# A change to a kernel

A Trainium2 kernel in raw Bass. Each change is traced through the code before it is run; then its result is given, and at the end why.

## The inputs

From the reference program:

~~~python
D_MODEL = 1024
BATCH = 1
SEQ = 1024
DEPTH = 1
N_META = 16
SSM_WIDTH = 1024
SSM_GROUP = 16
SSM_GROUPS = SSM_WIDTH // SSM_GROUP
SSM_STATE = 64
DT_MIN = 1e-3
DT_MAX = 1e-1
HGRN_WIDTH = 1024
HGRN_HEAD_DIM = 128
HGRN_HEADS = HGRN_WIDTH // HGRN_HEAD_DIM
HGRN_CHUNK = 16
D_FF = 2816
CONV_WIDTH = 3
EPS = 1e-6
IN_COLS = SSM_WIDTH + 4 * HGRN_WIDTH + 2 * D_MODEL
DEPTH_2 = 2
GRID_W = 64
CTX_LEN = 256
POOL_WINDOWS = (2, 4, 8, 16)
POOL_GROUPS = len(POOL_WINDOWS)
POOL_GROUP_DIM = D_MODEL // 8
POOL_WIDTH = POOL_GROUPS * POOL_GROUP_DIM
SGU_HEADS = 4
SGU_HEAD_DIM = D_MODEL // 8
SGU_WIDTH = SGU_HEADS * SGU_HEAD_DIM
CHUNK = 128
AB_IN = 2 * POOL_WIDTH + 3 * SGU_WIDTH
AB_MIX = POOL_WIDTH + SGU_WIDTH
FNET_HEADS = 4
FNET_HEAD_DIM = D_MODEL // 8
FNET_WIDTH = FNET_HEADS * FNET_HEAD_DIM
MLA_HEADS = 8
QK_NOPE = 64
QK_ROPE = 32
V_DIM = 64
Q_LORA = D_MODEL // 4
KV_LORA = D_MODEL // 8
MLA_WIDTH = MLA_HEADS * V_DIM
CD_MIX = FNET_WIDTH + MLA_WIDTH
Q_BLOCK = 128
def setup_inputs(seed=0):
    out = dict(first_inputs(seed))
    for name, value in second_inputs(seed + 1).items():
        if name != "x":
            out[name + "_2"] = value
    return out
def setup_inputs(seed=0):
    import zlib
    import numpy as np
    out = dict(_drawn_inputs(seed))
    spreads = {}
    factors = {'mix_norm_g': 3.55,
     'ssm_lambda_re': 64.0,
     'ssm_lambda_im': 3.138,
     'ssm_log_dt': 3.21,
     'ssm_b_re': 4.493,
     'ssm_b_im': 4.443,
     'ssm_c_re': 4.468,
     'ssm_c_im': 4.458,
     'hgrn_norm_g': 8.0,
     'ffn_norm_g': 4.077,
     'conv_b': 7.816,
     'final_norm_g': 2.891,
     'ctx_2': 8.0,
     'c_ctx_2': 8.0,
     'ab_b_mod_2': 8.0,
     'ab_pool_scale_2': 8.0,
     'ab_sgu_b_2': 8.0,
     'ab_ln_b_2': 5.548,
     'cd_b_mod_2': 8.0,
     'cd_q_norm_2': 8.0,
     'cd_kv_norm_2': 8.0,
     'cd_w_q_up_2': 8.0,
     'cd_w_kv_up_2': 4.381,
     'cd_ln_b_2': 5.703,
     'cd_fnet_w_2': 2.93}
    for name, (base, spread) in spreads.items():
        noise = np.random.default_rng([zlib.crc32(name.encode()), seed]).standard_normal(out[name].shape)
        drawn = base * np.exp(spread * noise) if base else spread * noise
        out[name] = __import__('jax').numpy.asarray(drawn.astype(out[name].dtype))
    for name, factor in factors.items():
        out[name] = (out[name] * factor).astype(out[name].dtype)
    return out
~~~

## The kernel

This version passes the check below. Parts that the changes do not touch are left out, as marked.

~~~python
from contextlib import ExitStack, contextmanager
import numpy as np
import concourse.bass as bass
from concourse import mybir
F32 = mybir.dt.float32
F32R = mybir.dt.float32r
ACT = mybir.ActivationFunctionType
ALU = mybir.AluOpType
AX = mybir.AxisListType
P = 128
D = 1024
# ... lines 12 to 17 stand in the diff
NCH = T1 // TAU
NPAIR = G // 2
HH = 8
CH = 32
NC = T1 // CH
# ... lines 23 to 28 left out
NH, NOPE, ROPE, VD = 8, 64, 32, 64
QL, KVL = 256, 128
class Halves:
    def __init__(self, first, second):
        self.parts, self.half = (first, second), first.shape[1]
    def __getitem__(self, key):
# ... lines 35 to 49 stand in the diff
    def __enter__(self):
        return self
    def sb(self, name, shape, dt=F32):
        return self.ctx.enter_context(self.nc.sbuf_tensor(f"{self.name}_{name}", list(shape), dt))
    def ps(self, name, shape, dt=F32):
        return self.ctx.enter_context(self.nc.psum_tensor(f"{self.name}_{name}", list(shape), dt))
    def sem(self, name):
        s = self.nc.alloc_semaphore(f"{self.name}_{name}")
        self.sems.append(s)
        return s
# ... lines 60 to 64 left out
class Chain:
    def __init__(self, eng, sem, n=0):
        self.eng, self.sem, self.n = eng, sem, n
    def inc(self, ins):
        ins.then_inc(self.sem, 1)
        self.n = self.n + 1
        return self.n
    def do(self, ins):
        self.eng.wait_ge(self.sem, self.inc(ins))
    @contextmanager
    def loop(self, trips, per):
        base = self.n
        with self.eng.Fori(0, trips) as i:
# ... lines 78 to 95 stand in the diff
        places = stage or [ph.sb(f"wstage{j}", (P, kt * P)) for j in range(2)]
        stage = [s[:, 0:kt * P] for s in places]
        early = 16 if warm else 0
# ... lines 99 to 106 stand in the diff
        high_ready, low_ready = ph.sem("high_ready"), ph.sem("low_ready")
        psum_full, psum_free = ph.sem("psum_full"), ph.sem("psum_free")
        out_ready = ph.sem("out_ready")
        act_step, dve_step = ph.sem("act_step"), ph.sem("dve_step")
# ... lines 111 to 117 stand in the diff
        half = mt // 2
        ns = len(sides)
        with nc.Block() as block:
            @block.sync
            def _(sp):
                def load(m, j, i):
# ... lines 124 to 134 stand in the diff
                    load_sides(j, j)
                if half > 1:
                    with sp.Fori(0, half - 1) as i:
                        for j in range(2):
                            sp.wait_ge(low_ready, 2 * i + j + 1)
                            load(2 * i + j + 2, j, i)
                        for j in range(2 if ns or store is not None else 0):
# ... lines 142 to 144 left out
                if following is not None:
                    for j in range(2):
                        sp.wait_ge(low_ready, mt - 1 + j)
                        k = following.shape[-1]
                        sp.dma_start(places[j][:, 0:k], following[j]).then_inc(w_landed[j], 16)
                for j in range(2):
                    put(mt - 2 + j, j)
                if following is not None:
                    for j in range(2):
                        sp.wait_ge(w_landed[j], 16 * (half + 1) - early)
                if store is not None:
                    for j in range(2):
                        sp.wait_ge(out_stored[j], 16 * half)
            @block.tensor
            def _(pe):
                with pe.Fori(0, half) as i:
# ... lines 161 to 167 stand in the diff
                def high(m, j, i):
                    if not (warm and isinstance(i, int) and i == 0):
                        act.wait_ge(w_landed[j], 16 * (i + 1) - early)
                    act.activation(wh[j][:, :], stage[j], ACT.Copy).then_inc(high_ready, 1)
                def one(m, j, i):
                    act.wait_ge(psum_full, m + 1)
# ... lines 174 to 176 left out
                if half > 1:
                    with ch.loop(half - 1, int(2 * steps[0])) as i:
# ... lines 179 to 184 left out
            def _(dve):
                ch = Chain(dve, dve_step)
                def low(m, j, i):
                    dve.wait_ge(high_ready, m + 1)
                    dve.tensor_tensor(wl[j][:, :], stage[j], wh[j][:, :].bitcast(F32),
                                      ALU.subtract).then_inc(low_ready, 1)
                def one(m, j, i):
                    dve.wait_ge(psum_full, m + 1)
                    if store is not None and i is not None:
# ... lines 194 to 199 stand in the diff
                    dve.wait_ge(psum_full, j + 1)
                    dve_epi(dve, j, j, 0, ch)
                    if half > 1:
                        low(j + 2, j, 1)
                if half > 2:
                    base = ch.n
                    with dve.Fori(1, half - 1) as i:
                        ch.n = base + (i - 1) * int(2 * steps[1])
# ... lines 208 to 210 left out
                    ch.n = base + (half - 2) * int(2 * steps[1])
                if half > 1:
                    for j in range(2):
                        one(mt - 2 + j, j, half - 1)
            if extra is not None:
                extra(block, e)
# ... lines 217 to 223 stand in the diff
        with nc.Block() as block:
# ... lines 225 to 237 stand in the diff
    act.activation(out, out, ACT.Exp, scale=-0.5).then_inc(sem, 1)
def prepare_input(nc, c, x_in, x, acc):
    with Phase(nc, "pre") as ph:
        t = [ph.sb(f"t{j}", (P, T1)) for j in range(2)]
        s = [ph.sb(f"s{j}", (P, T1)) for j in range(2)]
        v = ph.sb("v", (P, T1))
        landed = [ph.sem(f"landed{j}") for j in range(2)]
        squared, used, step = ph.sem("squared"), ph.sem("used"), ph.sem("step")
        with nc.Block() as block:
            @block.sync
            def _(sp):
                for m in range(DT):
                    if m >= 2:
                        sp.wait_ge(used, m - 1)
                    sp.dma_start(t[m % 2][:, :], x_in[m]).then_inc(landed[m % 2], 16)
            @block.scalar
            def _(act):
                for m in range(DT):
                    act.wait_ge(landed[m % 2], 16 * (m // 2 + 1))
                    if m >= 2:
                        act.wait_ge(used, m - 1)
                    act.activation(s[m % 2][:, :], t[m % 2][:, :], ACT.Square).then_inc(squared, 1)
            @block.vector
            def _(dve):
                ch = Chain(dve, step)
                for m in range(DT):
                    dve.wait_ge(landed[m % 2], 16 * (m // 2 + 1))
                    ch.do(dve.tensor_scalar(v[:, :], t[m % 2][:, :], c["mix_g"][:, m:m + 1], None, ALU.mult))
                    ch.do(split(dve, ch, x[0][:, m, :], x[1][:, m, :], v[:, :]))
                    dve.wait_ge(squared, m + 1)
                    if m == 0:
                        ins = dve.tensor_copy(acc[:, :], s[0][:, :])
                    else:
                        ins = dve.tensor_tensor(acc[:, :], acc[:, :], s[m % 2][:, :], ALU.add)
                    ins.then_inc(used, 1)
                    dve.wait_ge(used, m + 1)
def epi_scale_store(scale):
    def epi(e):
# ... lines 276 to 286 stand in the diff
        return act, dve
    return epi, (0, 1)
def epi_gate(add):
    def epi(e):
        gate = [e.ph.sb(f"gate{j}", (P, e.n)) for j in range(2)]
        gate_ready = e.ph.sem("gate_ready")
        def act(eng, m, j, i, ch):
            eng.wait_ge(e.side_landed[0][j], 16 * (i + 1))
# ... lines 295 to 309 stand in the diff
def epi_glu(x):
    def epi(e):
        gate = [e.ph.sb(f"gate{j}", (P, e.n)) for j in range(2)]
        gate_ready = e.ph.sem("gate_ready")
        def act(eng, m, j, i, ch):
            eng.activation(sview(gate[j][:, :], e.n), pview(e.ps[j], e.n), ACT.Sigmoid).then_inc(gate_ready, 1)
        def dve(eng, m, j, i, ch):
            eng.wait_ge(gate_ready, m + 1)
# ... lines 318 to 324 stand in the diff
def epi_residual_norm(x, g, acc):
    def epi(e):
        sq = [e.ph.sb(f"sq{j}", (P, e.n)) for j in range(2)]
        v = e.ph.sb("v", (P, e.n))
# ... lines 329 to 349 stand in the diff
class Order:
    def __init__(self, *names):
        self.names = names
    def at(self, i, name):
        return i * len(self.names) + self.names.index(name) + 1
def hgrn(nc, c, t, pin, x, mod):
    MT = 6 * DT
    MS, MB = MT // HH, 4
# ... lines 358 to 362 left out
    AB = Order("k_rows", "silu", "square", "raw", "log_square", "root")
    PF = Order("v_turned", "scores")
    PB = Order("k_turned", "out", "norm")
    with Phase(nc, "hgrn") as ph:
# ... lines 367 to 372 left out
        raw, square, root = w("raw"), w("square"), w("root")
        gx, warm = w("gx", NC), w("warm", 1)
        cond, mb, mw = ph.sb("cond", (P, DT, 2)), w("mod_bias", MT), [w(f"mod_w{j}", DT * P) for j in range(MB)]
        vt = ph.sb("vt", (P, 9, P))
        kt = ph.sb("kt", (P, 8, 4, P))
# ... lines 378 to 385 left out
        landed = {n: ph.sem(f"{n}_landed") for n in "qfvo"}
# ... lines 387 to 389 left out
        kv_full, kv_used, zeroed = ph.sem("kv_full"), ph.sem("kv_used"), ph.sem("zeroed")
        cond_in, cond_ready, mod_step = ph.sem("cond_in"), ph.sem("cond_ready"), ph.sem("mod_step")
        mod_in, mod_used = [ph.sem(f"mod_w_in{j}") for j in range(MB)], ph.sem("mod_w_used")
        def steps(eng, step):
# ... lines 394 to 398 left out
        with nc.Block() as block:
            @block.sync
            def _(sp):
                def load(n, buf, sec, h):
                    sp.dma_start(buf[:, :], pin[h + sec * DT]).then_inc(landed[n], 16)
# ... lines 404 to 425 left out
                sp.dma_start(mb[:, :], t["b_mod"]).then_inc(cond_in, 16)
# ... lines 427 to 442 left out
            def _(act):
                def gate(h):
                    act.wait_ge(landed["f"], 16 * (h + 1))
# ... lines 446 to 449 left out
                def exponentials(h, j):
                    act.wait_ge(vf, VF.at(h, "g_b"))
                    act.activation(e1[:, :], fp[:, :], ACT.Exp).then_inc(af, 1)
                    act.activation(e2[:, :], fp[:, :], ACT.Exp, scale=-1.0).then_inc(af, 1)
# ... lines 454 to 458 left out
                def k_rows(h):
                    act.wait_ge(pb, PB.at(h, "k_turned"))
                    for u in range(2):
                        r = CH * u
                        ins = act.activation(kt[r:r + CH, :, u, :],
                                             flat[r:r + CH, 0:1024].rearrange("p (b x) -> p b x", x=P), ACT.Copy)
                    ins.then_inc(ab, 1)
                def step(h, j, last):
# ... lines 467 to 471 left out
                    act.wait_ge(landed["o"], 16 * (h + 1))
# ... lines 473 to 476 left out
                    act.activation(square[:, :], po[:, 0:T1], ACT.Square).then_inc(ab, 1)
                    act.activation(raw[:, :], po[:, 0:T1], ACT.Copy).then_inc(ab, 1)
# ... lines 479 to 493 left out
            def _(pe):
                def turn_v(h):
                    pe.wait_ge(landed["v"], 16 * (h + 1))
# ... lines 497 to 516 left out
                def step(h, j, last):
# ... lines 518 to 548 left out
                    pe.wait_ge(ab, AB.at(h, "raw"))
# ... lines 550 to 638 left out
        landed = [ph.sem(f"landed{j}") for j in range(2)]
# ... lines 640 to 672 left out
def s5(nc, c, t, pin, up, yc):
    NP, NQ = NPAIR, 8
    with Phase(nc, "s5") as outer:
# ... lines 676 to 682 left out
        with Phase(nc, "s5w") as ph:
# ... lines 684 to 700 left out
            landed, step, sc = ph.sem("landed"), ph.sem("vector_step"), ph.sem("scalar_step")
            zeroed, w_ready, ker_ready = ph.sem("zeroed"), ph.sem("w_ready"), ph.sem("kernel_ready")
# ... lines 703 to 709 left out
            with nc.Block() as block:
# ... lines 711 to 762 left out
                def _(dve):
# ... lines 764 to 846 left out
                    dve.memset(toep[:, :, :, :], 0.0).then_inc(zeroed, 1)
                    dve.wait_ge(zeroed, 3)
                    dve.sem_inc(zeroed, 1)
                    for n in range(8):
# ... lines 851 to 855 left out
                        ins.then_inc(made_even, 1)
# ... lines 857 to 887 left out
        with Phase(nc, "s5m") as ph:
# ... lines 889 to 895 left out
            step, zeroed = ph.sem("vector_step"), ph.sem("zeroed")
# ... lines 897 to 902 left out
            with nc.Block() as block:
                @block.sync
                def _(sp):
                    for n in range(rounds):
                        for par in range(2):
                            sp.wait_ge(gelu, NT * (2 * n + par + 1))
# ... lines 909 to 968 left out
                def _(dve):
                    ch = Chain(dve, step)
                    tt = dve.tensor_tensor
                    def turns(n):
# ... lines 973 to 981 left out
                        while k < NCH - 1:
                            m = min(k, NCH - 1 - k)
                            s = slice(1, m + 1)
                            d = slice(k + 1, k + 1 + m)
# ... lines 986 to 992 left out
                            ch.do(tt(wi[:, :, d], u, v, ALU.add))
                            k *= 2
                    def turned_back(n):
                        for trip, (a, b) in enumerate(trips):
                            f = NT * n + trip
# ... lines 998 to 1000 left out
                            s = slice(a, b)
# ... lines 1002 to 1009 left out
                            ch.do(tt(er[:, s, :], t1[:, s, :], t2[:, s, :], ALU.add))
                    def states_of(n):
                        wr, wi = w_re[n % 2], w_im[n % 2]
                        for e in (er, ei):
                            flat = e[:, :, :].rearrange("p a c -> p (a c)")
                            ch.do(dve.tensor_tensor_scan(flat, dec[:, :, :].rearrange("p a c -> p (a c)"), flat, 0.0,
                                                         ALU.mult, ALU.add))
                        w = slice(0, NCH - 1)
                        ch.inc(tt(t1[:, :, w], er[:, :, w], wr[:, :, w], ALU.mult))
                        ch.do(tt(t2[:, :, w], ei[:, :, w], wi[:, :, w], ALU.mult))
                        if n:
                            dve.wait_ge(y_full, 2 * NT * n)
# ... lines 1022 to 1024 left out
                        ch.do(tt(si[:, :, 1:], t1[:, :, w], t2[:, :, w], ALU.add))
                        dve.sem_inc(states, 1)
                    dve.memset(sr[:, :, 0:1], 0.0).then_inc(zeroed, 1)
                    dve.memset(si[:, :, 0:1], 0.0).then_inc(zeroed, 1)
                    dve.wait_ge(zeroed, 2)
                    for n in range(rounds):
                        turns(n)
                        turned_back(n)
# ... lines 1033 to 1063 stand in the diff
def epi_residual():
    def epi(e):
        def act(eng, m, j, i, ch):
# ... lines 1067 to 1073 stand in the diff
        return act, dve
    return epi, (0, 1)
def epi_gated_residual(mod, n):
    def epi(e):
        scaled = [e.ph.sb(f"scaled{j}", (P, n)) for j in range(2)]
        scaled_ready = e.ph.sem("scaled_ready")
        def act(eng, m, j, i, ch):
            eng.wait_ge(e.side_landed[0][j], 16 * (i + 1))
            eng.activation(scaled[j][:, :], e.side[0][j][:, :], ACT.Copy, scale=ALPHA).then_inc(scaled_ready, 1)
        def dve(eng, m, j, i, ch):
            eng.wait_ge(scaled_ready, m + 1)
            for s, (a, b) in enumerate(((0, SEQ), (SEQ, n))[:1 if n == SEQ else 2]):
                ins = eng.scalar_tensor_tensor(out=e.out[j][:, a:b], in0=e.ps[j][:, a:b],
                                               scalar=mod[:, bass.ds(m + 2 * DT, 1), s],
                                               in1=scaled[j][:, a:b], op0=ALU.mult, op1=ALU.add)
                ch.do(ins)
# ... lines 1090 to 1092 left out
    return epi, (0, 1 if n == SEQ else 2)
def modulate(act, sem, done, mod, m, x, v, h, n):
    for s, (a, b) in enumerate(((0, SEQ), (SEQ, n))):
        act.activation(h[:, a:b], v[:, a:b], ACT.Identity, bias=mod[:, m, s:s + 1],
                       scale=mod[:, DT + m, s:s + 1]).then_inc(sem, 1)
    act.wait_ge(sem, done + 2)
    act.activation(x[0][:, m, :], h[:, :], ACT.Copy).then_inc(sem, 1)
def finish_first(nc, c, hd, ctx, x1, rms, mod, x):
    with Phase(nc, "finish") as ph:
        NB = 4
# ... lines 1103 to 1105 left out
        landed = [ph.sem(f"landed{j}") for j in range(NB)]
        stored = [ph.sem(f"stored{j}") for j in range(NB)]
        normed, modulated, low = ph.sem("normed"), ph.sem("modulated"), ph.sem("low")
        with nc.Block() as block:
            @block.sync
# ... lines 1111 to 1117 stand in the diff
                for m in range(DT):
                    sp.wait_ge(normed, m + 1)
                    sp.dma_start(x1[m], v[m % NB][:, :]).then_inc(stored[m % NB], 16)
                    if m + NB < DT:
# ... lines 1122 to 1127 left out
            def _(dve):
                for m in range(DT + 1):
# ... lines 1130 to 1137 left out
                    dve.wait_ge(landed[j], 32 * (m // NB + 1))
                    dve.scalar_tensor_tensor(out=v[j][:, 0:SEQ], in0=a[j][:, META:META + SEQ],
                                             scalar=c["final_g"][:, m:m + 1], in1=rms[:, META:META + SEQ],
                                             op0=ALU.mult, op1=ALU.mult).then_inc(normed, 1)
            @block.scalar
            def _(act):
                for m in range(DT):
                    act.wait_ge(normed, m + 1)
                    act.wait_ge(landed[m % NB], 32 * (m // NB + 1))
# ... lines 1147 to 1149 left out
def layer_norm(nc, name, c, vd, n, g, b, out, mod=None, x=None):
    with Phase(nc, name) as ph:
# ... lines 1152 to 1154 left out
        sq = [ph.sb(f"sq{j}", (P, n)) for j in range(2)]
        ps = ph.ps("mean_sum", (P, 1536))
        pq = ph.ps("square_sum", (P, 1536))
        landed = [ph.sem(f"landed{m}") for m in range(DT)]
        summed, centred, squared, sq_used, rooted = (ph.sem(s) for s in ("summed", "centred", "squared", "sq_used",
                                                                         "rooted"))
        step, done, stored = ph.sem("step"), ph.sem("done"), ph.sem("stored")
        with nc.Block() as block:
            @block.sync
            def _(sp):
                for m in range(DT):
                    sp.dma_start(v[:, m, :], vd[m]).then_inc(landed[m], 16)
# ... lines 1167 to 1171 left out
            def _(pe):
                for m in range(DT):
                    pe.wait_ge(landed[m], 16)
# ... lines 1175 to 1178 left out
                for m in range(DT):
                    pe.wait_ge(squared, m + 1)
# ... lines 1181 to 1185 left out
            def _(act):
                act.wait_ge(summed, 1)
                act.activation(mean[:, :], ps[:, 0:n], ACT.Copy, scale=1.0 / D).then_inc(summed, 1)
                for m in range(DT):
# ... lines 1190 to 1192 left out
                    act.activation(sq[m % 2][:, :], v[:, m, :], ACT.Square).then_inc(squared, 1)
# ... lines 1194 to 1201 left out
            def _(dve):
                ch = Chain(dve, step)
                dve.wait_ge(summed, 2)
                for m in range(DT):
                    dve.wait_ge(landed[m], 16)
                    dve.tensor_tensor(v[:, m, :], v[:, m, :], mean[:, :], ALU.subtract).then_inc(centred, 1)
                dve.wait_ge(rooted, 2)
                dve.wait_ge(centred, DT)
                for m in range(DT + 1):
                    if m < DT:
                        ch.do(dve.scalar_tensor_tensor(out=v[:, m, :], in0=v[:, m, :], scalar=g[:, m:m + 1],
                                                       in1=root[:, :], op0=ALU.mult, op1=ALU.mult))
                        dve.tensor_scalar(v[:, m, :], v[:, m, :], b[:, m:m + 1], None, ALU.add).then_inc(done, 1)
# ... lines 1215 to 1219 left out
def pool_and_gate(nc, c, t, z, x):
    NCK = T2 // P
    PAD, W = 8, 8 + SEQ + 16 + CTX + 8
    with Phase(nc, "mixer") as ph:
        a, ga, inv = ph.sb("a", (P, T2)), ph.sb("ga", (P, T2)), ph.sb("inv", (P, T2))
        pad = ph.sb("pad", (P, W))
        s = [ph.sb(f"s{k}", (P, W)) for k in range(4)]
        d, sga = ph.sb("d", (P, T2)), ph.sb("silu_a", (P, T2))
        pw, scale = ph.sb("pool_w", (P, 4, P)), ph.sb("pool_scale", (P, 4))
# ... lines 1229 to 1233 left out
        ps = ph.ps("pooled", (P, 1536))
# ... lines 1235 to 1239 left out
        step, zeroed, rooted = ph.sem("step"), ph.sem("zeroed"), ph.sem("rooted")
# ... lines 1241 to 1244 left out
        with nc.Block() as block:
# ... lines 1246 to 1267 left out
            def _(act):
                for g in range(4):
                    act.wait_ge(stats, g + 1)
                    act.activation(root[:, :], mv[:, :, 1], ACT.Sqrt, bias=c["eps"][:, 0:1]).then_inc(rooted, 1)
# ... lines 1272 to 1302 left out
            def _(dve):
                ch = Chain(dve, step)
                tt = dve.tensor_tensor
                for b in [pad] + s:
                    dve.memset(b[:, :], 0.0).then_inc(zeroed, 1)
                dve.wait_ge(zeroed, 5)
                dve.wait_ge(small, 64)
                for g in range(4):
# ... lines 1311 to 1332 left out
                    dve.wait_ge(rooted, g + 1)
# ... lines 1334 to 1370 left out
        landed, g_landed = ([ph.sem(f"{n}{j}") for j in range(2)] for n in ("f_in_landed", "gate_landed"))
        first, first_out, second, second_out = (ph.sem(n) for n in ("first", "first_out", "second", "second_out"))
# ... lines 1373 to 1462 left out
def mla_operands(nc, c, t, z, zk, qc, kc, vc, room):
    QT = QL // P
# ... lines 1465 to 1471 left out
        sq = [ph.sb(f"sq{k}", (P, SEQ)) for k in range(QT)] + [ph.sb("sq_kv", (P, T2))]
# ... lines 1473 to 1476 left out
        landed, squared, summed, rooted, normed = (ph.sem(n) for n in ("landed", "squared", "summed", "rooted",
                                                                       "normed"))
# ... lines 1479 to 1566 left out
def attention(nc, c, z, qc, kc, vc, x, room):
# ... lines 1568 to 1571 left out
    scale = float(KD) ** -0.5
    with Phase(nc, "attn") as ph:
# ... lines 1574 to 1583 left out
        zeroed, scored, maxed, rows_made, rows_out = (ph.sem(n) for n in (
# ... lines 1585 to 1587 left out
        step, landed, back, back_used, silu = (ph.sem(n) for n in ("step", "landed", "back", "back_used", "silu"))
        with nc.Block() as block:
            @block.sync
            def _(sp):
                for m in range(4):
                    sp.dma_start(dg[:, m, :], z[10 + m]).then_inc(landed, 16)
            @block.tensor
            def _(pe):
# ... lines 1596 to 1635 left out
                pe.wait_ge(zeroed, 2)
# ... lines 1637 to 1664 left out
            def _(act):
                def rows(h):
                    act.wait_ge(rows_made, h + 1)
                    act.activation(qc[KD:KD + 1, h, :], pa[KD:KD + 1, 0:SEQ], ACT.Copy,
                                   scale=-1.0).then_inc(rows_out, 1)
                act.wait_ge(landed, 64)
# ... lines 1671 to 1673 left out
                for h in range(NH):
                    for k in range(NKT):
                        if h + 1 < NH and k == NQT:
                            rows(h + 1)
                        for b in range(2):
# ... lines 1679 to 1682 left out
                            act.activation(pt[u % PROB_RING][:, :], pb[u % SCORE_RING][:, :], ACT.Exp,
                                           scale=scale).then_inc(exped, 1)
            @block.vector
            def _(dve):
# ... lines 1687 to 1691 left out
                def normalise(h):
                    for b in range(2):
# ... lines 1694 to 1696 left out
                        ins = dve.tensor_tensor(o[:, HQ * b:HQ * (b + 1), VD * h:VD * (h + 1)], sums[:, :, 0:VD],
                                                rr[:, :].unsqueeze(2).broadcast_to([P, HQ, VD]), ALU.mult)
                        ins.then_inc(normal, 1)
# ... lines 1700 to 1706 left out
                dve.memset(mx[:, 0:KD], 0.0).then_inc(zeroed, 1)
                dve.memset(zero[:, :], 0.0).then_inc(zeroed, 1)
# ... lines 1709 to 1720 left out
def setup(nc, ph, t, c):
# ... lines 1722 to 1728 left out
    with Phase(nc, "setup") as s:
        m, e0, e1 = (s.sb(n, (P, HH)) for n in ("m", "e0", "e1"))
        landed, step, ex = s.sem("landed"), s.sem("step"), s.sem("exponentials")
        with nc.Block() as block:
            @block.sync
            def _(sp):
                for n, sh in shapes.items():
                    sp.dma_start(c[n][:], t[n]).then_inc(landed, 16)
                sp.wait_ge(landed, 16 * len(shapes))
            @block.vector
            def _(dve):
                ch = Chain(dve, step)
                dve.memset(c["ones"][:, :], 1.0)
                dve.memset(c["eps"][:, :], EPS)
                dve.wait_ge(landed, 16 * len(shapes))
# ... lines 1744 to 1748 left out
                ch.do(dve.tensor_tensor(e1[:, :], e0[:, :], e1[:, :], ALU.add))
                ch.do(dve.reciprocal(e1[:, :], e1[:, :]))
                ch.do(dve.tensor_tensor(c["lb"][:, :], e0[:, :], e1[:, :], ALU.mult))
                ch.do(dve.tensor_scalar(c["one_minus_lb"][:, :], c["lb"][:, :], -1.0, 1.0, ALU.mult, ALU.add))
# ... lines 1753 to 1757 left out
def build(nc, t):
    def scratch(name, tiles, n):
        return nc.dram_tensor(name, (tiles, P, n), F32, kind="Internal").ap()
    t["p"] = scratch("p", 7 * DT, T1)
    t["y_glu"] = scratch("y_glu", DT, T1)
    t["mb"] = scratch("mb", DT, T1)
# ... lines 1764 to 1767 left out
    own = lambda s, a, m: a[m]
# ... lines 1769 to 1772 left out
    with Phase(nc, "mix") as outer:
        rms = outer.sb("inverse_rms", (P, T1))
        acc = outer.sb("squares", (P, T1))
        xa = pair(outer, "z", DT, T1)
# ... lines 1777 to 1789 stand in the diff
        t["y_chunks"] = scratch("y_chunks", DT, T1)
        s5(nc, c, t, t["p"], t["u_chunks"], t["y_chunks"])
        with Phase(nc, "first") as outer:
            xa, xb = pair(outer, "operand_a", DT, T1), pair(outer, "operand_b", DT, T1)
# ... lines 1794 to 1816 stand in the diff
        t["x1"], t["x2"] = scratch("x1", DT, T2), scratch("x2", DT, T2)
        t["v"], t["abz"] = scratch("v", DT, T2), scratch("abz", 20, T2)
        t["v_out"] = scratch("v_out", DT, SEQ)
# ... lines 1820 to 1826 stand in the diff
    with Phase(nc, "abm") as inner:
        xb = pair(inner, "operand", DT, T2)
        pool_and_gate(nc, c, t, t["abz"], xb)
        epi, steps = epi_gated_residual(mod, T2)
        dense(nc, "ab_out", t["ab_w_out"], DT, DT, xb, T2, epi, sides=(t["x1"],), side_at=own,
              store=lambda m: t["v"][m], steps=steps)
    with Phase(nc, "cdx") as inner:
        xa = pair(inner, "operand", DT, T2)
        stage = [inner.sb(f"weights{j}", (P, DT * P)) for j in range(2)]
        layer_norm(nc, "ab_norm", c, t["v"], T2, c["ab_g"], c["ab_b"], t["x2"], mod2, xa)
        epi, steps = epi_scale_store(None)
        dense(nc, "cd_in", t["cd_w_in"], 14, DT, xa, SEQ, epi, store=lambda m: t["cdz"][m], steps=steps,
              stage=stage, following=t["cd_w_kv"])
        epi, steps = epi_scale_store(None)
        dense(nc, "cd_kv", t["cd_w_kv"], 2, DT, xa, T2, epi, store=lambda m: t["cdk"][m], steps=steps,
              stage=stage, warm=True)
    with Phase(nc, "cdm") as inner:
# ... lines 1844 to 1850 left out
        with Phase(nc, "cdo") as o:
            xf = pair(o, "spectrum", 4, SEQ)
            fourier(nc, c, t, t["cdz"], xf)
            epi, steps = epi_gated_residual(mod2, SEQ)
            dense(nc, "cd_out", t["cd_w_out"], DT, DT, [Halves(xf[j], xv[j]) for j in range(2)], SEQ, epi,
                  sides=(t["x2"],), side_at=lambda s, a, m: a[m][:, 0:SEQ], store=lambda m: t["v_out"][m],
                  steps=steps)
# ... lines 1858 to 1863 left out
def layout(a):
    f = np.float32
    o = {}
    xt = np.zeros((DT, P, T1), f)
    xt[:, :, :META] = a["meta_tokens"].T.reshape(DT, P, META)
    xt[:, :, META:META + SEQ] = a["x"][0].T.reshape(DT, P, SEQ)
    o["xt"] = xt
# ... lines 1871 to 1874 left out
    for n, k in (("w_in", "w_in"), ("w_hgrn_proj", "w_hgrn_proj"), ("w_glu", "ssm_w_glu"),
# ... lines 1876 to 1889 left out
    o["w_up"] = np.ascontiguousarray(weight_tiles(a["w_up"][0])[order])
# ... lines 1891 to 1893 left out
        o[f"w_down{n}"] = weight_tiles(a["w_down"][0][r0:r1])
# ... lines 1895 to 1957 left out
~~~

## The check

Each version is built for the chip and then run in the instruction-level simulator with its race detector on. The run must end, and the outputs must be finite and agree with the reference within bounds. A version can fail by a data race, a semaphore race, a deadlock, NaN or inf, wrong values, a read of memory that it has not written, or a refusal by the build. The simulator fills memory that was never written with NaN and refuses most reads of bytes that still belong to an earlier tile.

## Change 1, to the kernel above

~~~diff
--- before.py
+++ after.py
@@ -12,6 +12,7 @@
 DT = D // P
 SEQ, META = 1024, 16
 T1 = 1056
+NT, NM, FIRST = 1044, 1026, META - 2
 EPS = 1e-6
 G, SG, SS = 64, 16, 64
 TAU = 8
@@ -35,15 +36,16 @@
         p, k, n = key
         return self.parts[k // self.half][p, k % self.half, n]
 def pieces(n):
-    if n == T1:
-        return [(b, 352 * b, 352) for b in range(3)]
+    if n in (NT, NM, T1):
+        w = n // 3
+        return [(b, w * b, w) for b in range(3)]
     return [(b, 512 * b, min(512, n - 512 * b)) for b in range((n + 511) // 512)]
 def pview(ps, n):
-    if n == T1:
-        return ps.rearrange("p (b x) -> p b x", b=3)[:, :, 0:352]
+    if n in (NT, NM, T1):
+        return ps.rearrange("p (b x) -> p b x", b=3)[:, :, 0:n // 3]
     return ps[:, 0:n]
 def sview(ap, n):
-    return ap.rearrange("p (b x) -> p b x", b=3) if n == T1 else ap
+    return ap.rearrange("p (b x) -> p b x", b=3) if n in (NT, NM, T1) else ap
 class Phase:
     def __init__(self, nc, name):
         self.nc, self.name, self.ctx, self.sems = nc, name, ExitStack(), []
@@ -78,18 +80,18 @@
             self.n = base + i * per
             yield i
         self.n = base + trips * per
-def split_matmuls(pe, ps, wh, wl, xh, xl, kt, n):
+def split_matmuls(pe, ps, wh, wl, xh, xl, kt, n, first):
     mm = None
     for b, c0, w in pieces(n):
         o = ps[:, 512 * b:512 * b + w]
         for k in range(kt):
             terms = ((wh, xh), (wl, xh), (wh, xl))
             for t, (a, x) in enumerate(terms):
-                mm = pe.matmul(o, a[:, k * P:(k + 1) * P], x[:, k, c0:c0 + w],
+                mm = pe.matmul(o, a[:, k * P:(k + 1) * P], x[:, k, first + c0:first + c0 + w],
                                start=(k == 0 and t == 0), stop=(k == kt - 1 and t == 2))
     return mm
 def dense(nc, name, weights, mt, kt, x, n, epi, sides=(), side_at=None, store=None, extra=None, steps=(0, 0),
-          off=0, stage=None, warm=False, following=None):
+          off=0, stage=None, warm=False, following=None, first=0, pad=0):
     assert mt % 2 == 0
     weights = weights[off:off + mt]
     with Phase(nc, name) as ph:
@@ -99,8 +101,9 @@
         wh = [ph.sb(f"whigh{j}", (P, kt * P), F32R) for j in range(2)]
         wl = [ph.sb(f"wlow{j}", (P, kt * P), F32R) for j in range(2)]
         side = [[ph.sb(f"side{s}_{j}", (P, n)) for j in range(2)] for s in range(len(sides))]
-        out = [ph.sb(f"out{j}", (P, n)) for j in range(2)]
+        out = [ph.sb(f"out{j}", (P, n + pad)) for j in range(2)]
         ps = [ph.ps(f"psum{j}", (P, 1536)) for j in range(2)]
+        zeroed = ph.sem("pad_zeroed")
         w_landed = [ph.sem(f"weights_landed{j}") for j in range(2)]
         side_landed = [[ph.sem(f"side{s}_landed{j}") for j in range(2)] for s in range(len(sides))]
         out_stored = [ph.sem(f"out_stored{j}") for j in range(2)]
@@ -111,7 +114,7 @@
         class E:
             pass
         e = E()
-        e.ph, e.side, e.out, e.ps, e.n = ph, side, out, ps, n
+        e.ph, e.side, e.out, e.ps, e.n, e.cols = ph, side, [o[:, 0:n] for o in out], ps, n, slice(first, first + n)
         e.psum_free, e.out_ready, e.act_step, e.dve_step = psum_free, out_ready, act_step, dve_step
         e.psum_full, e.side_landed = psum_full, side_landed
         act_epi, dve_epi = epi(e)
@@ -124,11 +127,11 @@
                     sp.dma_start(stage[j], weights[m]).then_inc(w_landed[j], 16)
                 def load_sides(m, j):
                     for s in range(ns):
-                        sp.dma_start(side[s][j][:, :], side_at(s, sides[s], m)).then_inc(side_landed[s][j], 16)
+                        sp.dma_start(side[s][j][:, :], side_at(s, sides[s], m)[:, first:first + n]).then_inc(side_landed[s][j], 16)
                 def put(m, j):
                     if store is not None:
                         sp.wait_ge(out_ready, m + 1)
-                        sp.dma_start(store(m), out[j][:, :]).then_inc(out_stored[j], 16)
+                        sp.dma_start(store(m)[:, first:first + n + pad], out[j][:, :]).then_inc(out_stored[j], 16)
                 for j in range(2):
                     if not warm:
                         load(j, j, 0)
@@ -161,7 +164,7 @@
                     for j in range(2):
                         pe.wait_ge(low_ready, 2 * i + j + 1)
                         pe.wait_ge(psum_free, 2 * i + j + 1)
-                        split_matmuls(pe, ps[j], wh[j], wl[j], x[0], x[1], kt, n).then_inc(psum_full, 1)
+                        split_matmuls(pe, ps[j], wh[j], wl[j], x[0], x[1], kt, n, first).then_inc(psum_full, 1)
             @block.scalar
             def _(act):
                 ch = Chain(act, act_step)
@@ -194,6 +197,10 @@
                         dve.wait_ge(out_stored[j], 16 * i)
                     dve_epi(dve, m, j, i, ch)
                 dve.sem_inc(psum_free, 2)
+                if pad:
+                    for j in range(2):
+                        dve.memset(out[j][:, n:n + pad], 0.0).then_inc(zeroed, 1)
+                    dve.wait_ge(zeroed, 2)
                 for j in range(2):
                     low(j, j, 0)
                 for j in range(2):
@@ -217,7 +224,7 @@
 def split(dve, ch, hi, lo, v):
     ch.do(dve.tensor_scalar(hi, v, 1.0, None, ALU.mult))
     return dve.tensor_tensor(lo, v, hi.bitcast(F32), ALU.subtract)
-def inverse_rms(nc, name, acc, out, rows, c, n):
+def inverse_rms(nc, name, acc, out, rows, c, n, first=0):
     with Phase(nc, name) as ph:
         ps = ph.ps("sum", (P, 1536))
         summed, rooted = ph.sem("summed"), ph.sem("rooted")
@@ -225,13 +232,13 @@
             @block.tensor
             def _(pe):
                 for b, c0, w in pieces(n):
-                    mm = pe.matmul(ps[:, 512 * b:512 * b + w], c["ones"][:, :], acc[:, c0:c0 + w],
+                    mm = pe.matmul(ps[:, 512 * b:512 * b + w], c["ones"][:, :], acc[:, first + c0:first + c0 + w],
                                    start=True, stop=True)
                 mm.then_inc(summed, 1)
             @block.scalar
             def _(act):
                 act.wait_ge(summed, 1)
-                inverse_root(act, sview(out[:, :], n), pview(ps, n), c["eps"][:, 0:1], 1.0 / rows, rooted)
+                inverse_root(act, sview(out[:, first:first + n], n), pview(ps, n), c["eps"][:, 0:1], 1.0 / rows, rooted)
 def inverse_root(act, out, mean_square, eps, scale, sem, n=0):
     act.activation(out, mean_square, ACT.Ln, bias=eps, scale=scale).then_inc(sem, 1)
     act.wait_ge(sem, n + 1)
@@ -276,11 +283,11 @@
         def act(eng, m, j, i, ch):
             pass
         def dve(eng, m, j, i, ch):
-            o = sview(e.out[j][:, :], e.n)
+            o = sview(e.out[j], e.n)
             if scale is None:
                 ins = eng.tensor_copy(o, pview(e.ps[j], e.n))
             else:
-                ins = eng.tensor_tensor(o, pview(e.ps[j], e.n), sview(scale[:, :], e.n), ALU.mult)
+                ins = eng.tensor_tensor(o, pview(e.ps[j], e.n), sview(scale[:, e.cols], e.n), ALU.mult)
             ch.do(ins)
             eng.sem_inc(e.psum_free, 1)
             eng.sem_inc(e.out_ready, 1)
@@ -295,15 +302,15 @@
             eng.activation(gate[j][:, :], e.side[0][j][:, :], ACT.Sigmoid).then_inc(gate_ready, 1)
         def dve(eng, m, j, i, ch):
             eng.wait_ge(gate_ready, m + 1)
-            ch.do(eng.tensor_tensor(sview(e.out[j][:, :], e.n), pview(e.ps[j], e.n),
+            ch.do(eng.tensor_tensor(sview(e.out[j], e.n), pview(e.ps[j], e.n),
                                     sview(gate[j][:, :], e.n), ALU.mult))
             eng.sem_inc(e.psum_free, 1)
             if add is None:
                 eng.sem_inc(e.out_ready, 1)
                 return
             eng.wait_ge(e.side_landed[1][j], 16 * (i + 1))
-            ch.do(eng.tensor_tensor(e.out[j][:, :], e.out[j][:, :], e.side[1][j][:, :], ALU.add))
-            ch.do(split(eng, ch, add[0][:, m, :], add[1][:, m, :], e.out[j][:, :]))
+            ch.do(eng.tensor_tensor(e.out[j], e.out[j], e.side[1][j][:, :], ALU.add))
+            ch.do(split(eng, ch, add[0][:, m, e.cols], add[1][:, m, e.cols], e.out[j]))
             eng.sem_inc(e.out_ready, 1)
         return act, dve
     return epi, ((0, 1) if add is None else (0, 4))
@@ -318,7 +325,7 @@
             eng.sem_inc(e.psum_free, 1)
             eng.wait_ge(e.side_landed[0][j], 16 * (i + 1))
             ch.do(eng.tensor_tensor(gate[j][:, :], e.side[0][j][:, :], gate[j][:, :], ALU.mult))
-            ch.do(split(eng, ch, x[0][:, m, :], x[1][:, m, :], gate[j][:, :]))
+            ch.do(split(eng, ch, x[0][:, m, e.cols], x[1][:, m, e.cols], gate[j][:, :]))
             eng.sem_inc(e.out_ready, 1)
         return act, dve
     return epi, (0, 3)
@@ -329,21 +336,21 @@
         sum_ready, squared = e.ph.sem("sum_ready"), e.ph.sem("squared")
         def act(eng, m, j, i, ch):
             eng.wait_ge(sum_ready, m + 1)
-            eng.activation(sq[j][:, :], e.out[j][:, :], ACT.Square).then_inc(squared, 1)
+            eng.activation(sq[j][:, :], e.out[j], ACT.Square).then_inc(squared, 1)
         def dve(eng, m, j, i, ch):
             eng.wait_ge(e.side_landed[0][j], 16 * (i + 1))
-            ch.do(eng.tensor_tensor(sview(e.out[j][:, :], e.n), pview(e.ps[j], e.n),
+            ch.do(eng.tensor_tensor(sview(e.out[j], e.n), pview(e.ps[j], e.n),
                                     sview(e.side[0][j][:, :], e.n), ALU.add))
             eng.sem_inc(e.psum_free, 1)
             eng.sem_inc(sum_ready, 1)
             if x is not None:
-                ch.do(eng.tensor_scalar(v[:, :], e.out[j][:, :], g[:, bass.ds(m, 1)], None, ALU.mult))
-                ch.do(split(eng, ch, x[0][:, m, :], x[1][:, m, :], v[:, :]))
+                ch.do(eng.tensor_scalar(v[:, :], e.out[j], g[:, bass.ds(m, 1)], None, ALU.mult))
+                ch.do(split(eng, ch, x[0][:, m, e.cols], x[1][:, m, e.cols], v[:, :]))
             eng.wait_ge(squared, m + 1)
             if isinstance(m, int) and m == 0:
-                ch.do(eng.tensor_copy(acc[:, :], sq[j][:, :]))
+                ch.do(eng.tensor_copy(acc[:, e.cols], sq[j][:, :]))
             else:
-                ch.do(eng.tensor_tensor(acc[:, :], acc[:, :], sq[j][:, :], ALU.add))
+                ch.do(eng.tensor_tensor(acc[:, e.cols], acc[:, e.cols], sq[j][:, :], ALU.add))
             eng.sem_inc(e.out_ready, 1)
         return act, dve
     return epi, (0, 5 if x is not None else 2)
@@ -1033,31 +1040,30 @@
                         states_of(n)
 def epi_conv(rms, conv, x, off):
     def epi(e):
-        raw = [e.ph.sb(f"raw{j}", (P, T1 + 2)) for j in range(2)]
-        cv = [e.ph.sb(f"conv{j}", (P, T1)) for j in range(2)]
-        gate = e.ph.sb("gate", (P, T1))
-        conv_ready, gate_ready, zeroed = e.ph.sem("conv_ready"), e.ph.sem("gate_ready"), e.ph.sem("zeroed")
+        n = e.n - 2
+        cols = slice(e.cols.start + 2, e.cols.stop)
+        raw = [e.ph.sb(f"raw{j}", (P, e.n)) for j in range(2)]
+        cv = [e.ph.sb(f"conv{j}", (P, n)) for j in range(2)]
+        gate = e.ph.sb("gate", (P, n))
+        conv_ready, gate_ready = e.ph.sem("conv_ready"), e.ph.sem("gate_ready")
         def act(eng, m, j, i, ch):
             if j == 0:
                 eng.wait_ge(conv_ready, i + 1)
                 eng.activation(gate[:, :], cv[0][:, :], ACT.Silu).then_inc(gate_ready, 1)
         def dve(eng, m, j, i, ch):
-            if isinstance(m, int) and m == j:
-                eng.memset(raw[j][:, 0:2], 0.0).then_inc(zeroed, 1)
-                eng.wait_ge(zeroed, m + 1)
-            ch.do(eng.tensor_tensor(sview(raw[j][:, 2:], T1), pview(e.ps[j], T1), sview(rms[:, :], T1), ALU.mult))
+            ch.do(eng.tensor_tensor(sview(raw[j][:, :], e.n), pview(e.ps[j], e.n), sview(rms[:, e.cols], e.n), ALU.mult))
             eng.sem_inc(e.psum_free, 1)
             col = lambda k: conv[:, bass.ds(m + off, 1), k]
             ch.do(eng.tensor_scalar(cv[j][:, :], raw[j][:, 2:], col(2), col(3), ALU.mult, ALU.add))
             for k in (1, 0):
-                ch.do(eng.scalar_tensor_tensor(out=cv[j][:, :], in0=raw[j][:, k:k + T1], scalar=col(k),
+                ch.do(eng.scalar_tensor_tensor(out=cv[j][:, :], in0=raw[j][:, k:k + n], scalar=col(k),
                                                in1=cv[j][:, :], op0=ALU.mult, op1=ALU.add))
             if j == 0:
                 eng.sem_inc(conv_ready, 1)
             else:
                 eng.wait_ge(gate_ready, i + 1)
                 ch.do(eng.tensor_tensor(cv[1][:, :], gate[:, :], cv[1][:, :], ALU.mult))
-                ch.do(split(eng, ch, x[0][:, i, :], x[1][:, i, :], cv[1][:, :]))
+                ch.do(split(eng, ch, x[0][:, i, cols], x[1][:, i, cols], cv[1][:, :]))
             eng.sem_inc(e.out_ready, 1)
         return act, dve
     return epi, (0, 5.5)
@@ -1067,7 +1073,7 @@
             pass
         def dve(eng, m, j, i, ch):
             eng.wait_ge(e.side_landed[0][j], 16 * (i + 1))
-            ch.do(eng.tensor_tensor(sview(e.out[j][:, :], e.n), pview(e.ps[j], e.n),
+            ch.do(eng.tensor_tensor(sview(e.out[j], e.n), pview(e.ps[j], e.n),
                                     sview(e.side[0][j][:, :], e.n), ALU.add))
             eng.sem_inc(e.psum_free, 1)
             eng.sem_inc(e.out_ready, 1)
@@ -1111,7 +1117,7 @@
             def _(sp):
                 def load(m):
                     j = m % NB
-                    sp.dma_start(a[j][:, :], hd[m]).then_inc(landed[j], 16)
+                    sp.dma_start(a[j][:, META:META + SEQ], hd[m][:, META:META + SEQ]).then_inc(landed[j], 16)
                     sp.dma_start(v[j][:, SEQ:], ctx[m]).then_inc(landed[j], 16)
                 for m in range(NB):
                     load(m)
@@ -1777,13 +1783,13 @@
         prepare_input(nc, c, t["xt"], xa, acc)
         inverse_rms(nc, "mix_rms", acc, rms, D, c, T1)
         epi, steps = epi_scale_store(rms)
-        dense(nc, "w_in", t["w_in"], 7 * DT, DT, xa, T1, epi, store=lambda m: t["p"][m], steps=steps)
+        dense(nc, "w_in", t["w_in"], 7 * DT, DT, xa, NT, epi, store=lambda m: t["p"][m], steps=steps, pad=T1 - NT)
     with Phase(nc, "yb") as outer:
         xb = pair(outer, "yb", DT, T1)
         hgrn(nc, c, t, t["p"], xb, mods)
         epi, steps = epi_gate(None)
-        dense(nc, "hgrn_proj", t["w_hgrn_proj"], DT, DT, xb, T1, epi, sides=(t["p"],),
-              side_at=lambda s, a, m: a[m + 6 * DT], store=lambda m: t["mb"][m], steps=steps)
+        dense(nc, "hgrn_proj", t["w_hgrn_proj"], DT, DT, xb, NM, epi, sides=(t["p"],),
+              side_at=lambda s, a, m: a[m + 6 * DT], store=lambda m: t["mb"][m], steps=steps, first=FIRST)
     with Phase(nc, "first_norms") as norms:
         rms = norms.sb("inverse_rms", (P, T1))
         t["u_chunks"] = scratch("u_chunks", DT, T1)
@@ -1794,23 +1800,24 @@
             stage = [outer.sb(f"weights{j}", (P, DT * P)) for j in range(2)]
             split_y(nc, t["y_chunks"], t["y_glu"], xa)
             epi, steps = epi_glu(xb)
-            dense(nc, "glu", t["w_glu"], DT, DT, xa, T1, epi, sides=(t["y_glu"],), side_at=own, steps=steps,
-                  stage=stage, following=t["w_ssm_proj"])
+            dense(nc, "glu", t["w_glu"], DT, DT, xa, NM, epi, sides=(t["y_glu"],), side_at=own, steps=steps,
+                  first=FIRST, stage=stage, following=t["w_ssm_proj"])
             epi, steps = epi_gate(xa)
-            dense(nc, "ssm_proj", t["w_ssm_proj"], DT, DT, xb, T1, epi, sides=(t["p"], t["mb"]),
+            dense(nc, "ssm_proj", t["w_ssm_proj"], DT, DT, xb, NM, epi, sides=(t["p"], t["mb"]), first=FIRST,
                   side_at=lambda s, a, m: a[m + 5 * DT] if s == 0 else a[m], steps=steps, stage=stage, warm=True,
                   following=t["w_out"])
             epi, steps = epi_residual_norm(xb, c["ffn_g"], rms)
-            dense(nc, "w_out", t["w_out"], DT, DT, xa, T1, epi, sides=(t["xt"],), side_at=own,
+            dense(nc, "w_out", t["w_out"], DT, DT, xa, NM, epi, sides=(t["xt"],), side_at=own, first=FIRST,
                   store=lambda m: t["h"][m], steps=steps, stage=stage, warm=True, following=t["w_up"])
-            inverse_rms(nc, "ffn_rms", rms, rms, D, c, T1)
+            inverse_rms(nc, "ffn_rms", rms, rms, D, c, NM, FIRST)
             f0, last = 0, 2
             for n, k in enumerate((8, 8, 6)):
                 epi, steps = epi_conv(rms, c["conv"], xa, 2 * f0)
-                dense(nc, f"up{n}", t["w_up"], 2 * k, DT, xb, T1, epi, steps=steps, off=2 * f0, stage=stage, warm=True,
+                dense(nc, f"up{n}", t["w_up"], 2 * k, DT, xb, NM, epi, steps=steps, off=2 * f0, stage=stage, warm=True,
+                      first=FIRST,
                       following=t[f"w_down{n}"])
                 epi, steps = epi_residual() if n < last else epi_residual_norm(None, None, rms)
-                dense(nc, f"down{n}", t[f"w_down{n}"], DT, k, xa, T1, epi, sides=(t["h"],), side_at=own,
+                dense(nc, f"down{n}", t[f"w_down{n}"], DT, k, xa, SEQ, epi, sides=(t["h"],), side_at=own, first=META,
                       store=lambda m: t["h"][m], steps=steps, stage=stage, warm=True,
                       following=t["w_up"][2 * (f0 + k):] if n < last else None)
                 f0 += k
@@ -1820,7 +1827,7 @@
         t["cdz"], t["cdk"] = scratch("cdz", 14, SEQ), scratch("cdk", 2, T2)
         with Phase(nc, "abx") as inner:
             xa = pair(inner, "operand", DT, T2)
-            inverse_rms(nc, "final_rms", rms, rms, D, c, T1)
+            inverse_rms(nc, "final_rms", rms, rms, D, c, SEQ, META)
             finish_first(nc, c, t["h"], t["ctx"], t["x1"], rms, mod, xa)
             epi, steps = epi_scale_store(None)
             dense(nc, "ab_in", t["ab_w_in"], 20, DT, xa, T2, epi, store=lambda m: t["abz"][m], steps=steps)
~~~

### Trace

1. The hunks in order.
- Constants: `NT, NM, FIRST = 1044, 1026, META - 2`, so FIRST is 14.
- `pieces`, `pview`, `sview`: three banks of `n // 3` columns for 1044, 1026 and 1056.
- `split_matmuls` and `dense`: `first` offsets the moving columns, `pad` widens `out`; new semaphore `pad_zeroed`; `e.out` becomes slices of n columns; `e.cols` is new.
- Sync block: side loads and stores slice DRAM columns from `first`.
- Vector block: a memset of the pad columns before the first `low`.
- `inverse_rms`: gains `first`.
- Epilogues scale_store, gate, glu, residual_norm and residual: the operand, `rms` and `acc` are indexed by `e.cols`.
- `epi_conv`: n becomes `e.n - 2`, and the memset of `raw` and its semaphore go.
- `finish_first`: loads only columns 16..1039 of `hd`.
- `build`: w_in at NT with pad 12; hgrn_proj, glu, ssm_proj, w_out and up at NM from 14; down at SEQ from 16; both rms calls follow.

2. PSUM geometry. For 1044, w = 348; for 1026, w = 342. Outputs are `ps[:, 512 * b:512 * b + w]`, so bytes 0, 2048 and 4096 start the pieces, each inside one 2 KiB bank, which meets the Trainium skill's PSUM page on one output per bank. `pview` takes the first `n // 3` of each 512, which is exactly what was written. For n = 1024, `pieces` gives (0,0,512) and (1,512,512), and `pview` gives `ps[:, 0:1024]`. No unwritten PSUM column is read.

3. Moving operands. First columns for NM are 14, 356 and 698, the last ending at 1040. For SEQ from 16 they are 16 and 528, ending at 1040. All lie inside T1 = 1056. Starts and widths are all even and 4-byte aligned, so the F32R operands keep element alignment and even counts. Nothing visible makes the new widths illegal.

4. Does the pad memset race with the store? `out[j]` is 1056 wide in w_in. `dve.memset(out[j][:, n:n + pad], 0.0).then_inc(zeroed, 1)` runs for j = 0 and 1, then `dve.wait_ge(zeroed, 2)`; both increments are needed. The first `eng.sem_inc(e.out_ready, 1)` follows that wait in the Vector program, and `put` waits `out_ready >= m + 1`. The epilogue writes only columns 0..1043, so the zeros stay for every trip (m = 0, 28, 55). Reuse of `out[j]` keeps `dve.wait_ge(out_stored[j], 16 * i)`. The store `store(m)[:, 0:1056]` matches `out[j][:, :]`. Ordered.

5. Are zeros the right values there? `xt` begins as zeros and is filled to column 1039, so the old products in columns 1044..1055 were W times 0, scaled by the finite inverse root of eps: zero. Full-width reads of `p`, such as `sp.dma_start(buf[:, :], pin[h + sec * DT])`, therefore meet written bytes with the old values. Columns 1040..1043 are still computed.

6. Slices of slices. `e.out[j]` is now an access pattern with n columns; `e.out[j][:, a:b]` in the gated residual slices it again, as `mod[:, m, s:s + 1]` and `a[m][:, 0:SEQ]` do with patterns elsewhere. `sview(e.out[j], 1044)` splits 1044 into 3 by 348 with an outer step of 348 inside a row of 1056; a later dim inside the partition is legal. For T2 callers first = 0 and pad = 0, so sides, stores and `out` are whole. For cd_out, `a[m][:, 0:SEQ][:, 0:1024]` is unchanged.

7. Who writes each moved read?
- mb: hgrn_proj stores 14..1039; ssm_proj loads 14..1039.
- `p` is whole, and `t["xt"]` is an input. `y_glu` has its writer in left-out lines, which the change leaves alone; a narrower part is read.
- `xb` by glu: 14..1039, read by ssm_proj over the same range. `xa` by ssm_proj: 14..1039, read by w_out.
- `xb` by w_out: 14..1039, read by all three up calls.
- `h` by w_out: 14..1039; down0 reads and stores 16..1039, down1 and down2 likewise; `finish_first` loads 16..1039.
- `a[j]` there is written at `META:META + SEQ` and read at `a[j][:, META:META + SEQ]`.

No range is read wider than it was written. Each phase's drains of `out_stored` stand before the next phase loads.

8. The norms. In w_out, m = 0 runs `ch.do(eng.tensor_copy(acc[:, e.cols], sq[j][:, :]))`, and later m add, so `rms` holds squares in 14..1039. `inverse_rms(..., NM, FIRST)` multiplies 14..355, 356..697 and 698..1039. Scalar waits `summed`, incremented by the last matmul, and the skill says that matmuls complete in program order; so writing `rms` in place is safe. `epi_conv` reads `rms[:, e.cols]`, the same range. down2 then copies over 16..1039, `inverse_rms` with (SEQ, META) covers it, and `finish_first` reads `rms[:, META:META + SEQ]`. Written throughout.

9. Does dropping the zero prefix alter the convolution? `raw` column c is now sequence column 14 + c. Output i reads `raw` at i, i + 1 and i + 2, that is columns 14 + i, 15 + i and 16 + i, for output column 16 + i. The old `raw` column t held sequence column t − 2, so output column t used t − 2, t − 1 and t. For i = 0 both use 14, 15 and 16; for i = 1023 both use 1037, 1038 and 1039. Columns 14 and 15 are true meta columns, and `cols` is 16..1039. Widths: `raw[:, 2:]` is 1024, `raw[:, 0:1024]` and `raw[:, 1:1025]` fit 1026. The zero prefix fed only output columns 0 and 1, now discarded.

10. Counters. The removed memset used `zeroed`, not the chain, and its only wait goes with it. Even j makes 4 chain steps, odd j makes 4 + 1 + 2 = 7; 11 per pair equals 2 × 5.5. The other epilogues change no step, so loop bases agree. `conv_ready` and `gate_ready` keep their pairs.

11. Does the name NT collide? `s5` uses `NT * (2 * n + par + 1)` where the printed module lines did not define NT before. Its binding stands in left-out lines; a binding inside `s5` shadows the new global, while one in module lines 23 to 28 would override 1044. The visible use, `for trip, (a, b) in enumerate(trips)`, ties it to s5's own trips, which suits a local. The lines that decide are left out, so this remains a small doubt only.

12. `first` as a parameter of `dense` has no visible rebinding, and `zeroed` there belongs to the phase with a distinct name. Buffers shrink or stay at 1056 columns, so space does not grow.

13. Weighing: no fault was found. The riskiest new access is the store of w_in with its pad columns, read later over all 1056; `dve.wait_ge(zeroed, 2)` before any `out_ready` increment closes it. The narrowed `h`, `mb` and `rms` ranges match writer to reader. The remaining doubt is the unseen binding of NT and builder limits on the new slices. The forecast is a pass.

Verdict before the run: it passes the check (chance of passing: 88 in 100).

### Result

The version passed the check. It also gave the right result on a Trainium2 chip.

## Why change 1 passed

A near version produced NaN or inf:

~~~text
NonfiniteError: h has 3840 nan elements, 2.840909090909091%
~~~

From that version to this one:

~~~diff
--- before.py
+++ after.py
@@ -1118,5 +1118,5 @@
                 def load(m):
                     j = m % NB
-                    sp.dma_start(a[j][:, :], hd[m]).then_inc(landed[j], 16)
+                    sp.dma_start(a[j][:, META:META + SEQ], hd[m][:, META:META + SEQ]).then_inc(landed[j], 16)
                     sp.dma_start(v[j][:, SEQ:], ctx[m]).then_inc(landed[j], 16)
                 for m in range(NB):
~~~

The change leaves columns of `h` unwritten, and `finish_first` is where they could most easily have been read. `w_out` now runs with `NM` = 1026 and `first=FIRST` = 14, and its store is `store(m)[:, first:first + n + pad]`, so `h` is written only in columns 14 to 1039. The `down` calls rewrite 16 to 1039. Of 1056 columns, 0 to 13 and 1040 to 1055 are never written: 30 per row. The line that keeps this right is `sp.dma_start(a[j][:, META:META + SEQ], hd[m][:, META:META + SEQ])`, which loads 16 to 1039 only.

The near version differs in that line alone and loads all of `hd[m]`. Its message fits by count: 3840 is 128 rows times 30 columns, and 2.8409 percent of 128 times 1056. The message names `h` but no instruction; that load is the only line that differs, and with it narrowed the version passes, so it is the read that was stopped. The printed arithmetic after it takes only `a[j][:, META:META + SEQ]`, so the extra columns would not have entered a result. The rule comes from the simulator: memory never written holds NaN, and the message shows that loading it from `h` ends the run.

The trace in hindsight. The forecast was right. Step 7 decided it: it matched the range written to `h`, 14 to 1039 and then 16 to 1039, with the narrowed load in `finish_first`, which is the line the near version lacks. One detail of step 1 is false: it lists `epi_residual` among the epilogues indexed by `e.cols`, but that hunk only replaces `e.out[j][:, :]` with `e.out[j]`; nothing later rests on it. Recounts hold: three pieces of 342 from 14 end at 1040, the convolution maps to 1037, 1038 and 1039 at the last output, and 4 + 7 chain steps equal 2 × 5.5. Step 7 passes over `xa` between `epi_conv` and the `down` calls, though step 9's `cols` of 16 to 1039 matches that read. The binding of `NT` in step 11 rested on left-out lines; the pass settles it, along with the doubt in step 13 about builder limits on the new slices.

To carry over. When a change narrows the columns that a stage stores to a DRAM scratch, compare every later load of that scratch with the new written range, including loads whose extra columns no arithmetic uses.
